# A change to a kernel

A Trainium2 kernel in Tile. Each change is traced through the code before it is run; then its result is given, and at the end why.

## The inputs

From the reference program:

~~~python
D_MODEL = 1024
BATCH = 1
SEQ = 256
DEPTH = 1
D_MIX = D_MODEL
D_CONF = D_MIX // 4
D_ATT = D_MIX // 4
D_SC = D_MIX // 4
D_POOL = D_MIX - D_CONF - D_ATT - D_SC
HEAD_DIM = 64
N_ATT_HEADS = D_ATT // HEAD_DIM
CONF_KERNEL = 31
SC_KERNEL = 3
POOL_WINDOWS = (2, 4, 8, 16)
N_POOL_GROUPS = len(POOL_WINDOWS)
POOL_GROUP_DIM = D_POOL // N_POOL_GROUPS
D_FF = 4 * D_MODEL
D_PLE = 256
Q_BLOCK = 128
EPS = 1e-6
SPLITS = (2 * D_CONF, D_ATT, D_ATT, D_ATT, N_ATT_HEADS, D_SC, D_SC, D_SC, D_POOL)
D_IN = sum(SPLITS)
SPLIT_IDX = tuple(int(s) for s in np.cumsum(SPLITS)[:-1])
DEPTH_2 = 2
N_EVEN = (DEPTH_2 + 1) // 2
N_ODD = DEPTH_2 // 2
ROPE_THETA = 10000.0
MLA_HEADS = 8
MLA_Q_LORA = 384
MLA_KV_LORA = 256
MLA_NOPE = 64
MLA_ROPE = 32
MLA_V = 64
DIFF_HEADS = 4
DIFF_HD = 64
DIFF_V = 2 * DIFF_HD
A_IN = MLA_Q_LORA + MLA_KV_LORA + MLA_ROPE + 2 * DIFF_HEADS * 2 * DIFF_HD + DIFF_HEADS * DIFF_V
A_MIX = MLA_HEADS * MLA_V + DIFF_HEADS * DIFF_V
SSM_HEADS = 8
def setup_inputs(seed=0):
    out = dict(first_inputs(seed))
    for name, value in second_inputs(seed + 1).items():
        if name != "x":
            out[name + "_2"] = value
    return out
def setup_inputs(seed=0):
    import zlib
    import numpy as np
    out = dict(_drawn_inputs(seed))
    spreads = {}
    factors = {'b_forget': 8.0,
     'conf_ln_g': 2.872,
     'conf_ln_b': 7.677,
     'pool_scale': 2.773,
     'g_ple_pre': 5.235,
     'a_q_norm_2': 8.0,
     'a_kv_norm_2': 8.0,
     'a_lq1_2': 5.757,
     'a_lk1_2': 200.0,
     'a_subln_2': 9.11,
     's_conv_b_2': 6.762,
     's_d_2': 200.0,
     's_norm_2': 39.65,
     'h_g_norm_2': 72.714,
     'h_lower_bound_2': 8.0,
     'norm_ffn_2': 5.936,
     'a_lq2_2': 5.433,
     'a_lk2_2': 4.901,
     's_dt_bias_2': 8.0,
     's_a_log_2': 8.0}
    for name, (base, spread) in spreads.items():
        noise = np.random.default_rng([zlib.crc32(name.encode()), seed]).standard_normal(out[name].shape)
        drawn = base * np.exp(spread * noise) if base else spread * noise
        out[name] = jnp.asarray(drawn.astype(out[name].dtype))
    for name, factor in factors.items():
        out[name] = (out[name] * factor).astype(out[name].dtype)
    return out
~~~

## The kernel

This version passes the check below. Parts that the changes do not touch are left out, as marked.

~~~python
from contextlib import ExitStack
import numpy as np
import concourse.bass as bass
import concourse.tile as tile
from concourse import mybir
F32 = mybir.dt.float32
F32R = mybir.dt.float32r
U32 = mybir.dt.uint32
AF = mybir.ActivationFunctionType
ALU = mybir.AluOpType
AX = mybir.AxisListType
P = 128
D = 1024
HD = 512
# ... lines 15 to 26 stand in the diff
def tall(cols, kt, step):
    return [(c, (k, min(k + step, kt))) for c in cols for k in range(0, kt, step)]
def spans(*ends):
# ... lines 30 to 37 stand in the diff
U_ATT = tall(C_ATT, 8, 2)
U_UQ = tall(spans(384, 768), 3, 2)
U_UKV = tall(spans(1024), 2, 1)
# ... lines 41 to 58 left out
class Net:
    def __init__(self, ctx, tc, I, out):
        self.tc, self.nc, self.I, self.out = tc, tc.nc, I, out
        ep = lambda n, b, **k: ctx.enter_context(tc.tile_pool(name=n, bufs=b, **k))
# ... lines 63 to 69 stand in the diff
        for b in range(NB):
# ... lines 71 to 77 stand in the diff
        self.bg = [[], []]
    def late_consts(self):
        nc = self.nc
        self.tri = self.const("tri", [P, P], self.I["c_tri"])
        self.negm = self.const("negm", [P, P], self.I["c_neg"])
        one = self.cst.tile([P, 8], F32, name="one")
        nc.gpsimd.memset(one, 1.0)
        self.ones = one[:, 0:1].to_broadcast([P, P])
        self.mhalf = self.cst.tile([P, 8], F32, name="mhalf")
        nc.gpsimd.memset(self.mhalf, -0.5)
    def const(self, name, shape, src, dt=F32):
# ... lines 89 to 94 left out
    def t(self, tag, shape, dt=F32):
        return self.wk.tile(shape, dt, tag=tag, name=self.name(tag), bufs=self.bufs.get(tag, 1))
    def s(self, n=8, p=P):
        return self.sm.tile([p, n], F32, tag="s", name=self.name("s"))
    def psum(self, tag, shape=(P, 512)):
        return self.ps.tile(list(shape), F32, tag=tag, name=self.name("p" + tag), bufs={"A": 6, "T": 2}[tag])
# ... lines 101 to 105 left out
    def gain(self, name):
        g = self.gp.tile([P, D], F32, tag="g", name=self.name("g"))
        self.nc.sync.dma_start(g, self.I[name].partition_broadcast(P))
        return g
    def pack(self, tag, total, items):
        t = self.t(tag, [P, total])
        o, out = 0, []
        for name, shape, bc in items:
            n = int(np.prod(shape))
            v = t[:, o:o + n]
            o += n
            if name is not None:
                self.nc.sync.dma_start(v, self.I[name].partition_broadcast(P) if bc else self.I[name])
            if len(shape) > 1:
                ax = "abcd"[:len(shape)]
                v = v.rearrange("p (" + " ".join(ax) + ") -> p " + " ".join(ax), **dict(zip(ax, shape)))
            out.append(v)
        assert o <= total, (tag, o, total)
        return out
    def rstd(self, ss, n, N):
        g = self.nc.gpsimd
        m, r = self.s(), self.s()
        g.tensor_scalar(m[:, :n], ss, 1.0 / N, EPS, op0=ALU.mult, op1=ALU.add)
        g.tensor_tensor(r[:, :n], m[:, :n], self.mhalf[:, :n], ALU.pow)
        return r
    def sumsq(self, src, out, scale=1.0):
        j = self.t("t2", [P, src.shape[-1]])
        self.nc.scalar.activation(j, src, AF.Square, scale=scale, accum_out=out)
    def tr4(self, srcs):
        ps = self.psum("T", [P, 4, P])
# ... lines 136 to 142 left out
    def tsplit(self, src, n, hl):
        ps = self.tr4([src[:, i * P:(i + 1) * P] for i in range(n)])
        self.split((hl[0][:, :n, :], hl[1][:, :n, :]), ps[:, :n, :])
# ... lines 146 to 149 left out
    def enter(self, b, h):
        nc = self.nc
# ... lines 152 to 198 stand in the diff
        raw = self.wp.tile([P, SLOT], F32, tag="raw", name=f"raw{i}", bufs=NRAW)
        nc.sync.dma_start(raw[:, :n], src)
        hi = self.wp.tile([P, SLOT], F32R, tag="whi", name=f"whi{i}", bufs=NSPLIT)
# ... lines 202 to 218 left out
    def chunks(self, name, units):
        src = self.I[name]
        o, out = 0, []
        for p in units:
            u = p[-1]
            n = usize(u)
            out.append((src[o:o + P * n].rearrange("(p n) -> p n", p=P), n, p))
            o += P * n
        return out
# ... lines 228 to 291 stand in the diff
    def log1pexp(self, x, n):
        nc = self.nc
        v = nc.vector
        a, u, d, r, z, s2, p, o = (self.s() for _ in range(8))
        v.scalar_tensor_tensor(a[:, :n], x, -1.0, x, op0=ALU.mult, op1=ALU.max)
        nc.scalar.activation(u[:, :n], a[:, :n], AF.Exp, scale=-1.0)
        v.tensor_scalar(d[:, :n], u[:, :n], 2.0, None, op0=ALU.add)
        v.reciprocal(r[:, :n], d[:, :n])
# ... lines 300 to 305 stand in the diff
        v.tensor_tensor(o[:, :n], p[:, :n], z[:, :n], ALU.mult)
        return o
    def soft(self, sc, out, G, scale):
        nc = self.nc
        mx, nm, sm, rs = self.s(), self.s(), self.s(), self.s()
# ... lines 311 to 317 left out
    def keysT(self, S, heads, kb, eng):
        tp = self.tr4([S(h)[:, kb * P:(kb + 1) * P] for h in heads])
# ... lines 320 to 322 left out
    def proj(self, name):
        st = self.st
        def fn(b, pay, w):
            ((c0, c1), (k0, k1)) = pay[0]
            h = c0 // HD
            if k0 == 0:
# ... lines 329 to 335 stand in the diff
        v = nc.vector
        st = self.st
# ... lines 338 to 349 left out
        def conf(b, ps):
# ... lines 351 to 377 left out
            yield
            tp = self.tr4([xn[:, 0:128], xn[:, 128:256]])
# ... lines 380 to 385 stand in the diff
                    nc.tensor.matmul(po[:, m, :], wpw[:, k, m * P:(m + 1) * P], su[:, k, :], start=k == 0, stop=k == 1)
            self.split(self.part(st[b]["ct"][0], 0, 2), po[:, 0:2, :])
        def forget(b, ps):
            c = self.t("t1", [P, 256])
            nc.scalar.activation(c, ps[:, 0:256], AF.Copy, scale=self.R[b])
            st[b]["scc"] = c
# ... lines 392 to 398 stand in the diff
            pc = self.psum("T")
# ... lines 400 to 402 left out
            cq = self.s()
# ... lines 404 to 410 left out
            ckm = self.t("t2", [P, 4, P])
# ... lines 412 to 418 stand in the diff
            q = self.t("t2", [P, 512])
# ... lines 420 to 433 stand in the diff
                w = pss[:, 0:2 * K].rearrange("p (a k) -> p a k", a=2)
                nc.tensor.matmul(w, QT[:, i, :], KTz[:, i, :, 0:K], start=True, stop=True)
                for j in range(2):
                    h = 2 * i + j
                    if b:
                        v.scalar_tensor_tensor(S[:, j, 0:P], w[:, j, 0:P], cq[:, h:h + 1], ck0[:, h, :],
# ... lines 440 to 455 stand in the diff
                for kb in range(b + 1):
                    nc.tensor.matmul(po[o:o + 64, h // 2, :], V[:, kb, h * 64:(h + 1) * 64], PT[kb][:, h, :],
# ... lines 458 to 461 left out
            for g in range(4):
# ... lines 463 to 466 left out
                if b:
# ... lines 468 to 473 stand in the diff
                nc.tensor.matmul(po[o:o + 64, g // 2, :], wpl[o:o + 64, g // 2, :], dT[o:o + 64, g // 2, :],
                                 start=True, stop=True)
            for m in range(2):
                hi, lo = (t[:, 2 + m, :] for t in st[b]["ct"][1])
# ... lines 478 to 480 left out
        def sconv(b, ps):
            tt = self.t("t2", [P, 512])
            v.scalar_tensor_tensor(tt[:, 0:256], ps[:, 0:256], self.R[b], st[b]["scc"], op0=ALU.mult, op1=ALU.mult)
            nc.scalar.activation(tt[:, 256:512], ps[:, 256:512], AF.Copy, scale=self.R[b])
# ... lines 485 to 490 stand in the diff
                v.tensor_scalar(a, cT[:, g, b * P:b * P + P], wsc[:, g, 0:1], None, op0=ALU.mult)
# ... lines 492 to 498 stand in the diff
            (c0, c1), (k0, k1) = pay[0]
# ... lines 500 to 506 left out
            if k1 == 8:
                self.task(b, parts[[c[0] for c in C_IN1].index(c0)](b, ps))
        return fn
# ... lines 510 to 515 stand in the diff
                if k0 == 0:
# ... lines 517 to 528 stand in the diff
                    st[b]["dn", h] = self.psum("A")
                rr = st[b]["r", j]
# ... lines 531 to 537 stand in the diff
        st = self.st
        def fn(b, pay, w):
# ... lines 540 to 560 left out
            if k1 == 8:
                sg = self.t("t2", [P, HD])
# ... lines 563 to 573 stand in the diff
                rr = st[b]["r", j]
                if k0 == 0:
                    st[b]["dn"] = [self.psum("A") for _ in range(2)]
                for h in range(2):
# ... lines 578 to 584 stand in the diff
            ps = st[b]["up"]
# ... lines 586 to 597 stand in the diff
        v = nc.vector
        st = self.st
# ... lines 600 to 602 left out
        DV = self.t("P4b", [P, 2, 512])
        rope, qn, kvn, sub, lv, kpe = self.pack("P6", 1536, [
# ... lines 605 to 642 left out
        def dqk(name):
            def run(b, ps):
                t = self.t("t2", [P, 8, 64])
                rot(t, ps.rearrange("p (n w) -> p n w", n=8), 8, 32, self.R[b], rope[:, b, 64:128], rope[:, b, 128:192])
                yield
                f = t.rearrange("p n w -> p (n w)")
                tp = self.tr4([f[:, i * P:(i + 1) * P] for i in range(4)])
                if name == "q":
                    st[b]["dq"] = self.t("t2", [P, 4, P])
                    nc.scalar.activation(st[b]["dq"], tp, AF.Copy)
# ... lines 653 to 658 stand in the diff
            w = ps[:, 0:G * K].rearrange("p (g k) -> p g k", g=G)
# ... lines 660 to 670 stand in the diff
                                 DKz[:, h, :, 0:K], start=True, stop=True)
# ... lines 672 to 681 stand in the diff
                        nc.tensor.matmul(po[:, i, :], PT[:, 2 * kb + i, :], DV[:, kb, h * P:(h + 1) * P],
                                         start=kb == 0, stop=kb == b)
# ... lines 684 to 701 stand in the diff
            nc.scalar.activation(Q[:, :, 0:64], q[:, :, 0:64], AF.Copy)
            rot(Q[:, :, 64:96], q[:, :, 64:96], 4, 16, 1.0, rope[:, b, 0:32], rope[:, b, 32:64])
            yield
            tp = self.tr4([Q[:, h, :] for h in range(4)])
# ... lines 706 to 708 left out
        def ukv(b, i, ps):
# ... lines 710 to 714 left out
            yield
# ... lines 716 to 721 stand in the diff
            for h0 in range(0, 4, G):
                pss = self.psum("A")
                for h in range(G):
# ... lines 725 to 735 stand in the diff
                for kb in range(b + 1):
# ... lines 737 to 743 stand in the diff
            if name == "in":
                if c0 == 0 and k0 == 0:
                    st[b]["ct"] = [self.xhalf(), self.xhalf()]
                if k0 == 0:
                    st[b]["acc"] = self.psum("A")
                ps = st[b]["acc"][:, :n]
# ... lines 750 to 760 stand in the diff
                if k1 == 3:
# ... lines 762 to 767 stand in the diff
                    self.mm3(st[b]["kv"][h], lambda k: (x[0][:, k, :], x[1][:, k, :]), range(k0, k1), w, 1024, h * HD,
                             h * HD + HD, k0 == 0, k1 == 2)
# ... lines 770 to 772 left out
    def mixer3(self, _):
        nc = self.nc
        v, gp = nc.vector, nc.gpsimd
        st = self.st
# ... lines 777 to 798 left out
        def evict(b, ps):
            t = self.t("t2", [P, 512])
            nc.scalar.activation(t, ps, AF.Copy, scale=self.R[b])
            return [t[:, i * P:(i + 1) * P] for i in range(4)]
# ... lines 803 to 811 stand in the diff
                v.tensor_scalar(T[:, h, :], T[:, h, :], lb[:, 4 + h:5 + h], lb[:, h:h + 1], op0=ALU.mult, op1=ALU.add)
                v.tensor_scalar(k[:, h, :], k[:, h, :], lb[:, 4 + h:5 + h], None, op0=ALU.mult)
# ... lines 814 to 821 stand in the diff
                    nc.tensor.matmul(p[:, h, :], k[:, h, :], q[:, h, :], start=True, stop=True)
                return p
# ... lines 824 to 829 stand in the diff
# ... lines 830 to 834 left out
                t0, t1 = T4[:, :, 0, 0:1], T4[:, :, 1, 0:1]
                v.tensor_tensor(q4[:, :, 1, :], q4[:, :, 1, :], t0.to_broadcast([P, m, n]), ALU.mult)
                gp.tensor_tensor(k4[:, :, 0, :], k4[:, :, 0, :], t1.to_broadcast([P, m, n]), ALU.mult)
# ... lines 838 to 851 stand in the diff
            for h in range(4):
                c = slice(h * P, (h + 1) * P)
# ... lines 854 to 856 left out
            o = self.t("t2", [P, 4, P])
            nc.scalar.activation(o, p, AF.Copy)
# ... lines 859 to 865 stand in the diff
        def hg(b, ps):
# ... lines 867 to 873 stand in the diff
                t = evict(b, ps)
                yield
                tp = self.tr4(t)
                gs = slice(4 * half, 4 * half + 4)
                nc.scalar.activation(XB[:, gs, b, 3:], tp, AF.Copy)
                if b == 0:
                    nc.scalar.activation(XB[:, gs, 1, 0:3], tp[:, :, P - 3:], AF.Copy)
                c = self.t("t2", [P, 4, P])
                for i in range(4):
                    g = 4 * half + i
                    a = c[:, i, :]
# ... lines 885 to 893 stand in the diff
                    nc.scalar.activation(st[b]["xs"], tp.rearrange("p a b -> p (a b)"), AF.Copy)
                    return
                pcb = self.psum("T", [P, 4, P])
                for g in range(2):
                    nc.tensor.matmul(pcb[:, g, :], c[:, g, :], c[:, 2 + g, :], start=True, stop=True)
                st[b]["cbm"] = self.t("t1", [P, 2, P])
                v.tensor_tensor(st[b]["cbm"], pcb[:, 0:2, :], self.tri.unsqueeze(1).to_broadcast([P, 2, P]), ALU.mult)
                if b == 0:
                    gp.tensor_copy(B0, c[:, 0:2, :])
                else:
                    p2 = self.psum("T", [P, 4, P])
                    for g in range(2):
# ... lines 906 to 911 stand in the diff
            nc.scalar.activation(z[:, 0:256], ps[:, 0:256], AF.Silu, scale=self.R[b])
# ... lines 913 to 919 stand in the diff
            gp.memset(ap[:, 8:], 0.0)
            v.tensor_tensor(ap[:, 0:8], dt, ah, ALU.mult)
            p = self.psum("T", [P, 4, P])
# ... lines 923 to 938 stand in the diff
                E = self.t("t2", [P, 4, P])
# ... lines 940 to 943 left out
# ... lines 944 to 949 stand in the diff
# ... lines 950 to 972 left out
        def fin(b, ps):
# ... lines 974 to 990 stand in the diff
            if c0 == 0 and k0 == 0:
                st[b]["ct"] = [self.xhalf(), self.xhalf()]
            if k0 == 0:
                st[b]["acc"] = self.psum("A")
            ps = st[b]["acc"][:, :n]
            self.mm3(ps, self.xof(b), range(k0, k1), w, n, 0, n, k0 == 0, k1 == 8)
# ... lines 997 to 1004 stand in the diff
# ... lines 1005 to 1015 left out
def _chunks(w, units):
    out = []
    for (n0, n1), (k0, k1) in units:
        c = w[k0 * P:k1 * P, n0:n1].reshape(k1 - k0, P, n1 - n0)
        out.append(c.transpose(1, 0, 2).reshape(-1))
    return out
# ... lines 1022 to 1051 left out
def prepare(inp):
    a = {k: np.asarray(v) for k, v in inp.items()}
    o = _consts()
    cat = lambda parts: np.concatenate(parts)
# ... lines 1056 to 1058 left out
    ix = np.r_[0:512, 1796:2052, 1280:1284, 512:1024, 1024:1280, 2052:2308, 1284:1796]
    o["w_in"] = cat(_chunks(w[:, ix], U_IN1))
    o["w_out"] = cat(_chunks(a["w_out"][0], U_SQ))
# ... lines 1062 to 1072 stand in the diff
    for l in range(2):
        o[f"w_ffn2_{l}"] = cat([_chunks(a[names[u[0]]][l], u[2:])[0] for u in ffn2_units()])
# ... lines 1075 to 1091 left out
def kernel(**inputs):
# ... lines 1093 to 1096 left out
    I = {k: nc.dram_tensor(f"in_{k}", v.shape, mybir.dt.from_np(v.dtype), kind="ExternalInput").ap()
# ... lines 1098 to 1103 left out
~~~

## The check

Each version is built for the chip and then run in the instruction-level simulator with its race detector on. The run must end, and the outputs must be finite and agree with the reference within bounds. A version can fail by a data race, a semaphore race, a deadlock, NaN or inf, wrong values, a read of memory that it has not written, or a refusal by the build. The simulator fills memory that was never written with NaN and refuses most reads of bytes that still belong to an earlier tile. Tile gives a tile its slot at its first write; tiles of one tag take their slots in the order in which the code first writes them, while other ready work may be reordered; a deadlock over slots is found when the kernel is built. The race detector takes semaphore waits and drains, with what follows from them, as order. Queue order serves between TensorE's matmuls and transposes, except in the row-tile case below; on another engine it does not order a compute instruction's write after an earlier compute instruction's read, whatever the distance. It also counts as data races, when nothing orders them, two engines on one PSUM bank and 32-partition quadrant, reads included; two matmuls from different row tiles of one tiling mode into one bank and quadrant; and two Pool instructions in which different Q7 cores both read or both write the same 16 partitions, the cores being counted from each operand's start partition. A wait on an engine's compute instruction covers its earlier compute instructions. Most reads of SBUF or PSUM bytes last written under another tensor's name are refused, padding included.

## Change 1, to the kernel above

~~~diff
--- before.py
+++ after.py
@@ -15,12 +15,11 @@
 NB = 2
 EPS = 1e-6
 SLOT = 1024
-NSPLIT = 10
+NSPLIT=7
 NRAW = 4
-LAG = 6
-PUMP = 1
+LAG=4
 XBUFS = 6
-T2BUFS = 12
+T2BUFS=22
 T1BUFS = 8
 def usize(u):
     return (u[0][1] - u[0][0]) * (u[1][1] - u[1][0])
@@ -30,8 +29,8 @@
     return list(zip((0,) + ends[:-1], ends))
 C_IN1 = spans(512, 772, 1284, 1796, 2308)
 C_SQ = spans(512, 1024)
-C_ATT = spans(384, 672, 1184, 1696, 2208)
-C_REC = spans(512, 1024, 1536, 2048, 2560, 2824, 3080, 3592)
+C_ATT = spans(288, 672, 1184, 1696, 2208)
+C_REC = spans(264, 776, 1288, 1800, 2312, 2824, 3080, 3592)
 U_IN1 = tall(C_IN1, 8, 2)
 U_SQ = tall(C_SQ, 8, 2)
 U_PP = tall(spans(1024), 2, 1)
@@ -63,7 +62,7 @@
         self.cst, self.wp, self.hp = ep("cst", 1), ep("wp", 1), ep("hp", 1)
         self.xp, self.gp, self.wk, self.sm = ep("xp", XBUFS), ep("gp", 2), ep("wk", 1), ep("sm", 48)
         self.ps = ep("ps", 1, space=bass.MemoryType.PSUM)
-        self.bufs = {"t2": T2BUFS, "t1": T1BUFS}
+        self.bufs = {"t2": T2BUFS, "t1": T1BUFS, "PT": 2}
         self.n = 0
         nc = self.nc
         self.H = [self.hp.tile([P, D], F32, name=f"H{b}") for b in range(NB)]
@@ -71,7 +70,7 @@
             for h in range(2):
                 c = slice(h * HD, (h + 1) * HD)
                 nc.sync.dma_start(self.H[b][:, c], I["x"][b * P:(b + 1) * P, c])
-        self.g_in = self.gain(LAYERS[0][1])
+        self.g_first = self.gain(LAYERS[0][1])
         self.ident = self.const("ident", [P, P], I["c_ident"])
         self.X = [[None, None], [None, None]]
         self.R, self.SS, self.Q = [None, None], [None, None], [None, None]
@@ -152,47 +151,49 @@
         c = slice(h * HD, (h + 1) * HD)
         if h == 0:
             self.SS[b] = self.s()
-        if self.last:
-            self.sumsq(self.H[b][:, c], self.SS[b][:, h:h + 1])
-        else:
+        li = self.li[b] + 1
+        g = self.gi[li]
+        last = li == self.total_layers
+        if not last:
             xg = self.t("t2", [P, HD])
-            nc.vector.tensor_tensor(xg, self.H[b][:, c], self.g_in[:, c], ALU.mult)
+            nc.vector.tensor_tensor(xg, self.H[b][:, c], g[:, c], ALU.mult)
+            yield
             self.X[b][h] = self.xhalf()
             self.tsplit(xg, 4, self.X[b][h])
-            self.sumsq(self.H[b][:, c], self.SS[b][:, h:h + 1])
+        self.sumsq(self.H[b][:, c], self.SS[b][:, h:h + 1])
         if h == 1:
             ss = self.SS[b]
             nc.gpsimd.tensor_tensor(ss[:, 2:3], ss[:, 0:1], ss[:, 1:2], ALU.add)
             self.R[b] = self.rstd(ss[:, 2:3], 1, D)[:, 0:1]
-            if self.last:
+            if last:
                 for i in range(2):
                     k = slice(i * HD, (i + 1) * HD)
                     y = self.t("t2", [P, HD])
-                    nc.vector.scalar_tensor_tensor(y, self.H[b][:, k], self.R[b], self.g_in[:, k],
-                                                   op0=ALU.mult, op1=ALU.mult)
+                    nc.vector.scalar_tensor_tensor(y, self.H[b][:, k], self.R[b], g[:, k], op0=ALU.mult, op1=ALU.mult)
                     nc.sync.dma_start(self.out[b * P:(b + 1) * P, k], y)
+            yield
     def residual(self, b, h, src):
-        with self.tc.high_priority():
-            c = slice(h * HD, (h + 1) * HD)
-            self.nc.vector.tensor_tensor(self.H[b][:, c], src, self.H[b][:, c], ALU.add)
-            self.enter(b, h)
+        c = slice(h * HD, (h + 1) * HD)
+        self.nc.vector.tensor_tensor(self.H[b][:, c], src, self.H[b][:, c], ALU.add)
+        yield from self.enter(b, h)
     def postnorm(self, b, h, src):
         nc = self.nc
-        with self.tc.high_priority():
-            if h == 0:
-                self.Q[b] = self.s(), src
-            ss, s0 = self.Q[b]
-            self.sumsq(src, ss[:, h:h + 1])
-            if h == 0:
-                return
-            nc.gpsimd.tensor_tensor(ss[:, 2:3], ss[:, 0:1], ss[:, 1:2], ALU.add)
-            r = self.rstd(ss[:, 2:3], 1, D)
-            for i, p in enumerate((s0, src)):
-                c = slice(i * HD, (i + 1) * HD)
-                y = self.t("t2", [P, HD])
-                nc.vector.scalar_tensor_tensor(y, p, r[:, 0:1], self.g_out[:, c], op0=ALU.mult, op1=ALU.mult)
-                nc.vector.tensor_tensor(self.H[b][:, c], self.H[b][:, c], y, ALU.add)
-                self.enter(b, i)
+        if h == 0:
+            self.Q[b] = self.s(), src
+        ss, s0 = self.Q[b]
+        self.sumsq(src, ss[:, h:h + 1])
+        if h == 0:
+            return
+        nc.gpsimd.tensor_tensor(ss[:, 2:3], ss[:, 0:1], ss[:, 1:2], ALU.add)
+        r = self.rstd(ss[:, 2:3], 1, D)
+        g = self.go[self.li[b]]
+        yield
+        for i, p in enumerate((s0, src)):
+            c = slice(i * HD, (i + 1) * HD)
+            y = self.t("t2", [P, HD])
+            nc.vector.scalar_tensor_tensor(y, p, r[:, 0:1], g[:, c], op0=ALU.mult, op1=ALU.mult)
+            nc.vector.tensor_tensor(self.H[b][:, c], self.H[b][:, c], y, ALU.add)
+            yield from self.enter(b, i)
     def load(self, i):
         nc = self.nc
         src, n = self.units[i][1:3]
@@ -228,64 +229,70 @@
     def task(self, b, gen):
         if next(gen, self) is not self:
             self.bg[b].append(gen)
-    def pump(self, b, n):
-        q = self.bg[b]
-        while q and n > 0:
-            if next(q[0], self) is self:
-                q.pop(0)
-            else:
-                n -= 1
+    def pump(self, b):
+        self.bg[b] = [g for g in self.bg[b] if next(g, self) is not self]
     def build(self, phases=99):
         layers = LAYERS[:phases]
-        self.units, ranges = [], []
+        self.units, self.bound = [], set()
         for li, (meth, pre, post, name, units, pool) in enumerate(layers):
-            a = len(self.units)
+            self.bound.add(len(self.units))
             for k, (src, n, pay) in enumerate(self.chunks(name, units)):
                 self.units.append((li, src, n, pay, bool(pool) and k % pool == pool - 1))
-            ranges.append((a, len(self.units)))
-        self.w, self.st = {}, [dict(), dict()]
-        ld, pos = 0, [0, 0]
-        self.last = False
-        def loads(k=0):
+        self.w, self.st, self.made = {}, [dict(), dict()], {}
+        self.gi, self.go = {0: self.g_first}, {}
+        total = len(self.units)
+        pos, freed, ld = [0, 0], 0, 0
+        lay = [-1, -1]
+        def loads(upto):
             nonlocal ld
-            while ld < len(self.units) and ld < min(pos[1] + NSPLIT, 10 ** 9 if k == 0 else k):
+            while ld < min(total, upto):
                 self.load(ld)
                 ld += 1
+        def blocked(b):
+            return pos[b] in self.bound and bool(self.bg[b])
         def step(b):
-            loads()
             i = pos[b]
-            li, src, n, pay = self.units[i][:4]
-            fns[b](b, pay, self.w[i])
+            li = self.units[i][0]
+            if lay[b] != li:
+                lay[b] = li
+                keep = self.st[b].get("ct")
+                self.st[b].clear()
+                self.st[b]["ct"] = keep
+                if b == 0:
+                    self.ahead(layers, li)
+            self.li[b] = li
+            self.made[li](b, self.units[i][3], self.w[i])
             pos[b] += 1
-            self.pump(b, PUMP)
-            self.pump(1 - b, PUMP)
         loads(3)
-        with self.tc.high_priority():
-            self.late_consts()
+        self.late_consts()
+        self.li = [-1, -1]
+        self.total_layers = len(layers)
+        for b in range(NB):
+            for h in range(2):
+                for _ in self.enter(b, h):
+                    pass
+        self.setup(layers, 0)
+        while pos[1] < total:
+            loads(freed + NSPLIT)
+            freed = pos[1]
+            can0 = pos[0] < min(total, ld) and not blocked(0)
+            can1 = pos[1] < pos[0] and not blocked(1)
+            if can1 and (pos[0] - pos[1] >= LAG or not can0):
+                step(1)
+            elif can0:
+                step(0)
             for b in range(NB):
-                for h in range(2):
-                    self.enter(b, h)
-        self.made = {}
-        fns = [None, None]
-        self.setup(layers, 0)
-        for li, (meth, pre, post, name, units, pool) in enumerate(layers):
-            a, z = ranges[li]
-            self.last = li + 1 >= len(layers)
-            self.g_out = self.gain(post) if post else None
-            nxt = layers[li + 1][1] if not self.last else "norm_final_2"
-            if nxt:
-                self.g_in = self.gain(nxt)
-            fns = [self.made[li]] * 2
-            for i in range(a, z):
-                step(0)
-                if i == a + 1:
-                    self.setup(layers, li + 1)
-                if i - LAG >= a:
-                    step(1)
-            self.pump(0, 10 ** 9)
-            while pos[1] < z:
-                step(1)
-            self.pump(1, 10 ** 9)
+                self.pump(b)
+        while self.bg[0] or self.bg[1]:
+            for b in range(NB):
+                self.pump(b)
+    def ahead(self, layers, li):
+        if layers[li][2]:
+            self.go[li] = self.gain(layers[li][2])
+        nxt = layers[li + 1][1] if li + 1 < len(layers) else "norm_final_2"
+        if nxt:
+            self.gi[li + 1] = self.gain(nxt)
+        self.setup(layers, li + 1)
     def setup(self, layers, li):
         if li < len(layers):
             self.made[li] = getattr(self, layers[li][0])(*layers[li][3:4])
@@ -300,6 +307,7 @@
         v.tensor_tensor(z[:, :n], u[:, :n], r[:, :n], ALU.mult)
         v.tensor_tensor(s2[:, :n], z[:, :n], z[:, :n], ALU.mult)
         v.tensor_scalar(p[:, :n], s2[:, :n], 1.0 / 17, None, op0=ALU.mult)
+        yield
         for k in (15, 13, 11, 9, 7, 5, 3):
             v.scalar_tensor_tensor(p[:, :n], p[:, :n], 1.0 / k, s2[:, :n], op0=ALU.add, op1=ALU.mult)
         v.tensor_scalar(p[:, :n], p[:, :n], 2.0, 2.0, op0=ALU.mult, op1=ALU.add)
@@ -329,7 +337,7 @@
                 st[b]["o"] = self.psum("A")
             self.mm3(st[b]["o"], self.xof(b, st[b]["ct"]), range(k0, k1), w, HD, 0, HD, k0 == 0, k1 == 8)
             if k1 == 8:
-                (self.postnorm if self.g_out is not None else self.residual)(b, h, st[b]["o"])
+                self.task(b, (self.postnorm if self.li[b] in self.go else self.residual)(b, h, st[b]["o"]))
         return fn
     def mixer1(self, _):
         nc = self.nc
@@ -380,6 +388,7 @@
             su = self.t("t1", [P, 2, P])
             for g in range(2):
                 nc.scalar.activation(su[:, g, :], tp[:, g, :], AF.Silu, scale=lng[:, g:g + 1], bias=lnb[:, g:g + 1])
+            yield
             po = self.psum("T", [P, 4, P])
             for m in range(2):
                 for k in range(2):
@@ -392,7 +401,7 @@
             f = self.s()
             v.scalar_tensor_tensor(f[:, 0:4], ps[:, 256:260], self.R[b], bfg, op0=ALU.mult, op1=ALU.add)
             yield
-            l = self.log1pexp(f[:, 0:4], 4)
+            l = yield from self.log1pexp(f[:, 0:4], 4)
             lf = lf0 if b == 0 else self.s()
             v.scalar_tensor_tensor(lf[:, 0:4], f[:, 0:4], 0.0, l[:, 0:4], op0=ALU.min, op1=ALU.subtract)
             yield
@@ -412,7 +421,8 @@
             v.tensor_tensor(ckm, pk, self.negm.unsqueeze(1).to_broadcast([P, 4, P]), ALU.subtract)
             if b == 0:
                 nc.scalar.activation(ck0, pk, AF.Copy)
-            st[b]["cq"], st[b]["ckm"] = cq, ckm
+            st[b]["cq", b], st[b]["ckm"] = cq, ckm
+            yield
         def qk(b, ps):
             r8 = self.s()
             nc.gpsimd.tensor_scalar(r8[:, 0:1], self.R[b], 0.125, None, op0=ALU.mult)
@@ -420,14 +430,17 @@
             nc.scalar.activation(q[:, 0:256], ps[:, 0:256], AF.Copy, scale=r8[:, 0:1])
             nc.scalar.activation(q[:, 256:512], ps[:, 256:512], AF.Copy, scale=self.R[b])
             yield
+            while ("cq", b) not in st[b]:
+                yield
             tp = self.tr4([q[:, i * P:(i + 1) * P] for i in range(4)])
             QT = self.t("t1", [P, 2, P])
             nc.scalar.activation(QT, tp[:, 0:2, :], AF.Copy)
             v.tensor_copy(KTz[0:64, :, 0, b * P:(b + 1) * P], tp[0:64, 2:4, :])
             v.tensor_copy(KTz[64:128, :, 1, b * P:(b + 1) * P], tp[64:128, 2:4, :])
             K = (b + 1) * P
-            cq, ckm = st[b]["cq"], st[b]["ckm"]
-            st[b]["S"] = []
+            cq, ckm = st[b]["cq", b], st[b]["ckm"]
+            yield
+            SS = []
             for i in range(2):
                 pss = self.psum("A")
                 S = self.t("t2", [P, 2, K])
@@ -440,16 +453,22 @@
                                                op0=ALU.add, op1=ALU.subtract)
                     v.scalar_tensor_tensor(S[:, j, b * P:K], w[:, j, b * P:K], cq[:, h:h + 1], ckm[:, h, :],
                                            op0=ALU.add, op1=ALU.subtract)
+                yield
                 rs = self.soft(S, S, 2, 1.0)
                 for j in range(2):
                     v.tensor_scalar(S[:, j, :], S[:, j, :], rs[:, j:j + 1], None, op0=ALU.mult)
-                st[b]["S"].append(S)
-                yield
+                SS.append(S)
+                yield
+            st[b]["S"] = SS
         def vpool(b, ps):
             nc.scalar.activation(V[:, b, :], ps, AF.Copy, scale=self.R[b])
             yield
+            while "S" not in st[b]:
+                yield
+            yield
             S = st[b]["S"]
             PT = [self.keysT(lambda h: S[h // 2][:, h % 2, :], range(4), kb, "av"[kb]) for kb in range(b + 1)]
+            yield
             po = self.psum("T", [P, 4, P])
             for h in range(4):
                 o = (h % 2) * 64
@@ -468,6 +487,7 @@
                     nc.tensor.matmul(dst, V[:, 0, vs], band[:, 2, g, :], start=False, stop=True)
             dT = self.t("t1", [P, 2, P])
             nc.scalar.activation(dT, pd[:, 0:2, :], AF.Copy)
+            yield
             po = self.psum("T", [P, 4, P])
             for g in range(4):
                 o = (g % 2) * 64
@@ -485,6 +505,8 @@
             yield
             tp = self.tr4([tt[:, i * P:(i + 1) * P] for i in range(4)])
             nc.scalar.activation(cT[:, :, 2 + b * P:2 + (b + 1) * P], tp[:, 0:2, :], AF.Copy)
+            bT = self.t("t1", [P, 2, P])
+            nc.scalar.activation(bT, tp[:, 2:4, :], AF.Copy)
             acc = self.t("t1", [P, 2, P])
             for g in range(2):
                 a = acc[:, g, :]
@@ -492,7 +514,8 @@
                 for j in range(1, 3):
                     v.scalar_tensor_tensor(a, cT[:, g, b * P + j:b * P + j + P], wsc[:, g, j:j + 1], a,
                                            op0=ALU.mult, op1=ALU.add)
-            v.tensor_tensor(acc, tp[:, 2:4, :], acc, ALU.mult)
+            yield
+            v.tensor_tensor(acc, bT, acc, ALU.mult)
             self.split(self.part(st[b]["ct"][1], 0, 2), acc)
         parts = (conf, forget, qk, vpool, sconv)
         def fn(b, pay, w):
@@ -510,6 +533,14 @@
     def ffn1(self, _):
         nc = self.nc
         st = self.st
+        def act(b, j, ps):
+            y = self.t("t2", [P, HD])
+            nc.scalar.activation(y, ps, AF.Relu, scale=self.R[b])
+            nc.scalar.activation(y, y, AF.Square)
+            yield
+            rr = self.t("t2", [P, 4, P], F32R), self.t("t2", [P, 4, P], F32R)
+            self.tsplit(y, 4, rr)
+            st[b]["r", j] = rr
         def fn(b, pay, w):
             kind, j, ((c0, c1), (k0, k1)) = pay
             if kind == "up":
@@ -517,12 +548,7 @@
                     st[b]["up"] = self.psum("A")
                 self.mm3(st[b]["up"], self.xof(b), range(k0, k1), w, HD, 0, HD, k0 == 0, k1 == 8)
                 if k1 == 8:
-                    y = self.t("t2", [P, HD])
-                    nc.scalar.activation(y, st[b]["up"], AF.Relu, scale=self.R[b])
-                    nc.scalar.activation(y, y, AF.Square)
-                    rr = self.t("t2", [P, 4, P], F32R), self.t("t2", [P, 4, P], F32R)
-                    self.tsplit(y, 4, rr)
-                    st[b]["r", j] = rr
+                    self.task(b, act(b, j, st[b]["up"]))
             else:
                 h = c0 // HD
                 if k0 == 0:
@@ -531,7 +557,7 @@
                 self.mm3(st[b]["dn", h], lambda k: (rr[0][:, k - 4 * j, :], rr[1][:, k - 4 * j, :]), range(k0, k1), w,
                          HD, 0, HD, k0 == 0, k1 == 32)
                 if k1 == 32:
-                    self.postnorm(b, h, st[b]["dn", h])
+                    self.task(b, self.postnorm(b, h, st[b]["dn", h]))
         return fn
     def ple(self, _):
         nc = self.nc
@@ -563,11 +589,19 @@
                 nc.scalar.activation(sg, st[b]["acc"], AF.Sigmoid, scale=self.R[b])
                 h = c0 // HD
                 nc.vector.tensor_tensor(sg, st[b]["pp"][h], sg, ALU.mult)
-                self.postnorm(b, h, sg)
+                self.task(b, self.postnorm(b, h, sg))
         return fn
     def ffn2(self, _):
         nc = self.nc
         st = self.st
+        def act(b, j, ps):
+            y = self.t("t2", [P, HD])
+            nc.scalar.activation(y[:, 0:256], ps[:, 0, :], AF.Silu, scale=self.R[b])
+            nc.vector.scalar_tensor_tensor(y[:, 256:512], ps[:, 1, :], self.R[b], y[:, 0:256], op0=ALU.mult, op1=ALU.mult)
+            yield
+            rr = self.t("t1", [P, 2, P], F32R), self.t("t1", [P, 2, P], F32R)
+            self.tsplit(y[:, 256:512], 2, rr)
+            st[b]["r", j] = rr
         def fn(b, pay, w):
             kind, j, ((c0, c1), (k0, k1)) = pay
             if kind == "dn":
@@ -578,7 +612,7 @@
                     self.mm3(st[b]["dn"][h], lambda k: (rr[0][:, k - 2 * j, :], rr[1][:, k - 2 * j, :]), range(k0, k1), w,
                              1024, h * HD, h * HD + HD, k0 == 0, k1 == 22)
                     if k1 == 22:
-                        self.residual(b, h, st[b]["dn"][h])
+                        self.task(b, self.residual(b, h, st[b]["dn"][h]))
                 return
             if kind == "gate" and k0 == 0:
                 st[b]["up"] = self.psum("A", [P, 2, 256])
@@ -586,12 +620,7 @@
             self.mm3(ps[:, int(kind == "up"), :], self.xof(b), range(k0, k1), w, 256, 0, 256, k0 == 0, k1 == 8)
             if kind == "gate" or k1 < 8:
                 return
-            y = self.t("t2", [P, HD])
-            nc.scalar.activation(y[:, 0:256], ps[:, 0, :], AF.Silu, scale=self.R[b])
-            nc.vector.scalar_tensor_tensor(y[:, 256:512], ps[:, 1, :], self.R[b], y[:, 0:256], op0=ALU.mult, op1=ALU.mult)
-            rr = self.t("t1", [P, 2, P], F32R), self.t("t1", [P, 2, P], F32R)
-            self.tsplit(y[:, 256:512], 2, rr)
-            st[b]["r", j] = rr
+            self.task(b, act(b, j, ps))
         return fn
     def mixer2(self, _):
         nc = self.nc
@@ -653,6 +682,7 @@
                 else:
                     v.tensor_copy(DKz[0:64, :, 0, b * P:(b + 1) * P], tp[0:64, :, :])
                     nc.scalar.activation(DKz[64:128, :, 1, b * P:(b + 1) * P], tp[64:128, :, :], AF.Copy)
+                    st[b]["dk"] = 1
             return run
         def probs(b, ps, G, scale):
             K = (b + 1) * P
@@ -660,11 +690,12 @@
             v.tensor_tensor(w[:, :, b * P:K], w[:, :, b * P:K], self.negm.unsqueeze(1).to_broadcast([P, G, P]), ALU.add)
             S = self.t("t2", [P, G, K])
             return S, self.soft(w, S, G, scale)
-        def diff(b, ps):
-            nc.scalar.activation(DV[:, b, :], ps, AF.Copy, scale=self.R[b])
+        def dsc(b):
+            while "dq" not in st[b] or "dk" not in st[b]:
+                yield
             yield
             K = (b + 1) * P
-            od = self.t("t2", [P, 4, P])
+            st[b]["ds"] = []
             for h in range(4):
                 pss = self.psum("A")
                 nc.tensor.matmul(pss[:, 0:2 * K].rearrange("p (g k) -> p g k", g=2), st[b]["dq"][:, h, :],
@@ -672,10 +703,22 @@
                 S, rs = probs(b, pss, 2, 64 ** -0.5)
                 r2 = self.s()
                 nc.gpsimd.tensor_tensor(r2[:, 0:1], rs[:, 1:2], lam[:, 1:2], ALU.mult)
-                PT = self.t("t2", [P, 4, P])
+                yield
+                yield
+                PT = self.t("PT", [P, 4, P])
                 tp = self.tr4([S[:, i, kb * P:(kb + 1) * P] for kb in range(b + 1) for i in range(2)])
                 m = 2 * (b + 1)
                 self.copy("av"[h % 2], PT[:, :m, :], tp[:, :m, :])
+                st[b]["ds"].append((PT, rs, r2))
+                yield
+        def diff(b, ps):
+            nc.scalar.activation(DV[:, b, :], ps, AF.Copy, scale=self.R[b])
+            yield
+            od = self.t("t2", [P, 4, P])
+            for h in range(4):
+                while len(st[b]["ds"]) <= h:
+                    yield
+                PT, rs, r2 = st[b]["ds"][h]
                 po = self.psum("T", [P, 4, P])
                 for i in range(2):
                     for kb in range(b + 1):
@@ -684,18 +727,22 @@
                 t = self.t("t1", [P, P])
                 nc.scalar.activation(t, po[:, 1, :], AF.Copy, scale=r2[:, 0:1])
                 v.scalar_tensor_tensor(od[:, h, :], po[:, 0, :], rs[:, 0:1], t, op0=ALU.mult, op1=ALU.add)
-                yield
+                if h % 2:
+                    yield
             ss = self.s()
             for h in range(4):
                 self.sumsq(od[:, h, :], ss[:, h:h + 1])
             r = self.rstd(ss[:, 0:4], 4, P)
+            yield
             for h in range(4):
                 v.scalar_tensor_tensor(od[:, h, :], od[:, h, :], r[:, h:h + 1], sub, op0=ALU.mult, op1=ALU.mult)
+            yield
             yield
             tp = self.tr4([od[:, h, :] for h in range(4)])
             hi, lo = st[b]["ct"][1]
             nc.scalar.activation(hi, tp, AF.Copy, scale=0.8)
             v.scalar_tensor_tensor(lo, tp, 0.8, hi.bitcast(F32), op0=ALU.mult, op1=ALU.subtract)
+            yield
         def uq(b, i, ps):
             q = ps.rearrange("p (h e) -> p h e", e=96)
             Q = self.t("t2", [P, 4, 96])
@@ -716,6 +763,9 @@
             tp = self.tr4([Kt[:, h, :] for h in range(4)])
             self.copy("av"[i], KT[:, 4 * i:4 * i + 4, b * P:(b + 1) * P], tp[0:96])
             yield
+            while ("q", i) not in st[b]:
+                yield
+            yield
             K = (b + 1) * P
             G = 4 // (b + 1)
             S = []
@@ -725,11 +775,14 @@
                     nc.tensor.matmul(pss[:, h * K:(h + 1) * K], st[b]["q", i][:, h0 + h, :], KT[:, 4 * i + h0 + h, 0:K],
                                      start=True, stop=True)
                 s, rs = probs(b, pss, G, 96 ** -0.5)
+                yield
                 for h in range(G):
                     v.tensor_scalar(s[:, h, :], s[:, h, :], rs[:, h:h + 1], None, op0=ALU.mult)
                     S.append(s[:, h, :])
                 yield
+            yield
             PT = [self.keysT(lambda h: S[h], range(4), kb, "av"[kb]) for kb in range(b + 1)]
+            yield
             po = self.psum("T", [P, 4, P])
             for h in range(4):
                 o = (h % 2) * 64
@@ -737,7 +790,7 @@
                     nc.tensor.matmul(po[o:o + 64, h // 2, :], V[:, kb, 4 * i + h, :], PT[kb][:, h, :],
                                      start=kb == 0, stop=kb == b)
             self.split(self.part(st[b]["ct"][0], 2 * i, 2 * i + 2), po[:, 0:2, :])
-        parts = (cqn, ckvn, dqk("q"), dqk("k"), diff)
+        parts = (ckvn, cqn, dqk("k"), dqk("q"), diff)
         def fn(b, pay, w):
             name, i, ((c0, c1), (k0, k1)) = pay
             n = c1 - c0
@@ -750,11 +803,13 @@
                 self.mm3(ps, self.xof(b), range(k0, k1), w, n, 0, n, k0 == 0, k1 == 8)
                 if k1 == 8:
                     self.task(b, parts[i](b, ps))
+                    if i == 3:
+                        self.task(b, dsc(b))
             elif name == "uq":
                 if k0 == 0:
                     st[b]["acc"] = self.psum("A")
                     while "cq" not in st[b]:
-                        self.pump(b, 1)
+                        self.pump(b)
                 ps = st[b]["acc"][:, :n]
                 x = st[b]["cq"]
                 self.mm3(ps, lambda k: (x[0][:, k, :], x[1][:, k, :]), range(k0, k1), w, n, 0, n, k0 == 0, k1 == 3)
@@ -762,6 +817,8 @@
                     self.task(b, uq(b, i, ps))
             else:
                 if k0 == 0:
+                    while "ckv" not in st[b]:
+                        self.pump(b)
                     st[b]["kv"] = [self.psum("A") for _ in range(2)]
                 x = st[b]["ckv"]
                 for h in range(2):
@@ -803,9 +860,11 @@
         def hf(b, ps):
             t = evict(b, ps)
             yield
-            q, k, T, sT = self.pack("P8b", 2048, [(None, (4, P), 0)] * 4)
+            q, k, T, sT = self.pack("P8b", 2048, [(None, (4, P), 0)] * 4) if b == 0 else (
+                self.t("t2", [P, 4, P]) for _ in range(4))
             st[b]["hg"] = q, k, T, sT
             tp = self.tr4(t)
+            st[b]["f"] = 1
             nc.scalar.activation(T, tp, AF.Sigmoid)
             nc.scalar.activation(k, tp, AF.Sigmoid, scale=-1.0)
             for h in range(4):
@@ -814,8 +873,11 @@
         def hq(b, ps):
             t = evict(b, ps)
             yield
+            while "f" not in st[b]:
+                yield
             q, k, T, sT = st[b]["hg"]
             nc.scalar.activation(q, self.tr4(t), AF.Silu)
+            yield
             def scores(k):
                 p = self.psum("A", [P, 4, P])
                 for h in range(4):
@@ -824,6 +886,7 @@
             p = scores(k)
             v.tensor_tensor(sT, p, self.ident.unsqueeze(1).to_broadcast([P, 4, P]), ALU.mult)
             v.tensor_tensor(q, q, T, ALU.mult)
+            yield
             flat = lambda a: a.rearrange("p h t -> p (h t)")
             for i in range(7):
                 n = 1 << i
@@ -838,14 +901,19 @@
                 if i < 6:
                     gp.tensor_tensor(t0, t0, t1, ALU.mult)
                 yield
+                yield
             if b == 0:
                 gp.tensor_copy(K0, k)
             else:
                 p = scores(K0)
                 st[b]["sO"] = self.t("t2", [P, 4, P])
                 nc.scalar.activation(st[b]["sO"], p, AF.Copy)
+            st[b]["lv"] = 1
         def hi(b, ps):
             nc.scalar.activation(V[:, b, :], ps, AF.Copy, scale=self.R[b])
+            yield
+            while "lv" not in st[b]:
+                yield
             yield
             sT = st[b]["hg"][3]
             p = self.psum("T", [P, 4, P])
@@ -859,7 +927,9 @@
             ss = self.s()
             for h in range(4):
                 self.sumsq(o[:, h, :], ss[:, h:h + 1])
+            yield
             r = self.rstd(ss[:, 0:4], 4, P)
+            yield
             for h in range(4):
                 v.scalar_tensor_tensor(o[:, h, :], o[:, h, :], r[:, h:h + 1], hgn, op0=ALU.mult, op1=ALU.mult)
             st[b]["o4"] = o
@@ -867,7 +937,10 @@
             g = self.t("t2", [P, 512])
             nc.scalar.activation(g, ps, AF.Silu, scale=self.R[b])
             yield
+            while "o4" not in st[b]:
+                yield
             v.tensor_tensor(g, g, st[b]["o4"].rearrange("p a b -> p (a b)"), ALU.mult)
+            yield
             self.tsplit(g, 4, st[b]["ct"][1])
         def conv(half):
             def run(b, ps):
@@ -885,9 +958,9 @@
                     v.tensor_scalar(a, XB[:, g, b, 0:P], cw[:, g, 0:1], cb[:, g:g + 1], op0=ALU.mult, op1=ALU.add)
                     for j in range(1, 4):
                         v.scalar_tensor_tensor(a, XB[:, g, b, j:j + P], cw[:, g, j:j + 1], a, op0=ALU.mult, op1=ALU.add)
-                    if i % 2:
-                        yield
+                    yield
                 nc.scalar.activation(c, c, AF.Silu)
+                yield
                 if half == 0:
                     tp = self.tr4([c[:, i, :] for i in range(4)])
                     st[b]["xs"] = self.t("t2", [P, 512])
@@ -906,6 +979,7 @@
                         nc.tensor.matmul(p2[:, g, :], B0[:, g, :], c[:, 2 + g, :], start=True, stop=True)
                     st[b]["cbo"] = self.t("t1", [P, 2, P])
                     nc.scalar.activation(st[b]["cbo"], p2[:, 0:2, :], AF.Copy)
+                st[b]["cbd"] = 1
             return run
         def ssd(b, ps):
             z = st[b]["z"] = self.t("t2", [P, 512])
@@ -913,7 +987,7 @@
             xd, dt = self.s(), self.s()
             v.scalar_tensor_tensor(xd, ps[:, 256:264], self.R[b], dtb, op0=ALU.mult, op1=ALU.add)
             yield
-            l = self.log1pexp(xd, 8)
+            l = yield from self.log1pexp(xd, 8)
             v.scalar_tensor_tensor(dt, xd, 0.0, l, op0=ALU.max, op1=ALU.add)
             yield
             ap = self.t("t1", [P, P])
@@ -923,16 +997,21 @@
             nc.tensor.matmul(p[:, 0, :], ap, self.tri, start=True, stop=True)
             AT = self.t("t1", [P, P])
             nc.scalar.activation(AT, p[:, 0, :], AF.Copy)
+            yield
             p2 = self.psum("T", [P, 4, P])
             nc.tensor.transpose(p2[:, 0, :], AT, self.ident)
             Aq = self.s()
             v.tensor_copy(Aq, p2[:, 0, 0:8])
+            while "xs" not in st[b]:
+                yield
             xs = st[b]["xs"].rearrange("p (h e) -> p h e", e=64)
             xh = self.t("t2", [P, 8, 64])
             gp.tensor_tensor(xh, xs, dt.unsqueeze(2).to_broadcast([P, 8, 64]), ALU.mult)
             xf = xh.rearrange("p h e -> p (h e)")
             y = self.t("t2", [P, 8, 64])
             gp.tensor_tensor(y, xs, dsk.unsqueeze(2).to_broadcast([P, 8, 64]), ALU.mult)
+            while "cbd" not in st[b]:
+                yield
             dc = self.s()
             for g in range(2):
                 pb = self.psum("A", [P, 4, P])
@@ -944,6 +1023,7 @@
                 if b == 0:
                     v.tensor_tensor(dc[:, 4 * g:4 * g + 4], pb[:, :, P - 1], Aq[:, 4 * g:4 * g + 4], ALU.subtract)
                 nc.scalar.activation(E, E, AF.Exp)
+                yield
                 v.tensor_tensor(E, E, st[b]["cbm"][:, g, :].unsqueeze(1).to_broadcast([P, 4, P]), ALU.mult)
                 yield
                 py = self.psum("A", [P, 2, 2, P])
@@ -974,17 +1054,24 @@
             z = st[b]["z"]
             nc.scalar.activation(z[:, 256:512], ps, AF.Silu, scale=self.R[b])
             yield
+            while "y" not in st[b]:
+                yield
+            yield
             y = st[b]["y"]
             gp.tensor_tensor(y, y, z, ALU.mult)
+            yield
             ss = self.s()
             for g in range(2):
                 self.sumsq(y[:, g * 256:(g + 1) * 256], ss[:, g:g + 1])
             r = self.rstd(ss[:, 0:2], 2, 256)
+            yield
             for g in range(2):
                 c = slice(g * 256, (g + 1) * 256)
                 v.scalar_tensor_tensor(y[:, c], y[:, c], r[:, g:g + 1], snm[:, c], op0=ALU.mult, op1=ALU.mult)
+            yield
             self.tsplit(y, 4, st[b]["ct"][0])
-        parts = (hf, hq, hi, conv(0), conv(1), ssd, fin, hg)
+            yield
+        parts = (ssd, hf, hq, conv(0), conv(1), hi, fin, hg)
         def fn(b, pay, w):
             (c0, c1), (k0, k1) = pay[0]
             n = c1 - c0
@@ -997,8 +1084,8 @@
             if k1 == 8:
                 self.task(b, parts[[c[0] for c in C_REC].index(c0)](b, ps))
         return fn
-W_ATT = [("in", i, u) for i, c in enumerate(C_ATT) for u in tall([c], 8, 2)]
-W_ATT += [("uq", u[0][0] // 384, u) for u in U_UQ] + [("ukv", 0, u) for u in U_UKV]
+W_ATT = [[("in", i, u) for u in tall([c], 8, 2)] for i, c in enumerate(C_ATT)]
+W_ATT = sum(W_ATT[:3], []) + [("ukv", 0, u) for u in U_UKV] + [("uq", u[0][0] // 384, u) for u in U_UQ] + sum(W_ATT[3:], [])
 W_PLE = [("proj", u) for u in U_PP] + [("gate", u) for u in U_SQ]
 one = lambda us: [(u,) for u in us]
 LAYERS = [
@@ -1062,11 +1149,12 @@
     f = [_chunks(a["w_up" if u[0] == "up" else "w_down"][0], u[2:])[0] for u in ffn1_units()]
     o["w_ffn1"] = cat(f)
     o["w_ple"] = cat(_chunks(a["w_ple_proj"][0], U_PP) + _chunks(a["w_ple_gate"][0], U_SQ))
-    o["w_attn"] = cat(_chunks(a["a_w_in_2"][0], U_ATT) + _chunks(a["a_w_uq_2"][0], U_UQ)
-                      + _chunks(a["a_w_ukv_2"][0], U_UKV))
+    ix = np.r_[384:672, 0:384, 1184:1696, 672:1184, 1696:2208]
+    m = {"in": a["a_w_in_2"][0][:, ix], "uq": a["a_w_uq_2"][0], "ukv": a["a_w_ukv_2"][0]}
+    o["w_attn"] = cat([_chunks(m[u[0]], u[2:])[0] for u in W_ATT])
     o["w_attn_out"] = cat(_chunks(a["a_w_out_2"][0], U_SQ))
     w = a["s_w_in_2"][0]
-    ix = np.r_[2056:2568, 1544:2056, 2568:3080, 512:1024, 1024:1536, 0:256, 1536:1544, 256:512, 3080:3592]
+    ix = np.r_[0:256, 1536:1544, 2056:2568, 1544:2056, 512:1024, 1024:1536, 2568:3080, 256:512, 3080:3592]
     o["w_rec"] = cat(_chunks(w[:, ix], U_REC))
     o["w_rec_out"] = cat(_chunks(a["s_w_out_2"][0], U_SQ))
     names = {"gate": "ffn_gate_2", "up": "ffn_up_2", "dn": "ffn_down_2"}
~~~

### Trace

1. Hunks in order.
 - Constants: NSPLIT 10→7, LAG 6→4, PUMP dropped, T2BUFS 12→22.
 - C_ATT and C_REC are re-cut to 288/384 and 264-first.
 - Tag "PT" gets 2 slots.
 - `g_in`/`g_out` become `gi`/`go` per layer (pool gp, 2 slots).
 - `enter`, `residual`, `postnorm` and `log1pexp` become generators; high_priority is removed.
 - `pump` advances every task by one yield.
 - `build` becomes one loop that lets b=0 enter a layer while b=1 is still in the one before. `ahead` loads gains and sets up the next layer.
 - mixer1 keys "cq", b; `bT` is added in tag t1.
 - ffn1/ffn2 get `act` tasks.
 - mixer2 splits `dsc` from `diff`, with new part and unit order.
 - mixer3 gets flags, t2 tiles for b=1, and new part order.
 - `prepare` permutes columns.

2. Space. Three fewer hi slots of 1024 fp32 save 3·4096 = 12288 bytes; the lo split is in left-out lines, and at the same depth the saving is 24576. Ten more t2 slots of 2048 bytes cost 20480, and PT costs 2·2048 = 4096, so 24576. The growth is zero if lo follows NSPLIT. The lo line is unseen, so this is not a finding.

3. Do the columns match the parts? For attention, `ix = np.r_[384:672, 0:384, 1184:1696, 672:1184, 1696:2208]` has widths 288, 384, 512, 512, 512 and ends 288, 672, 1184, 1696, 2208. The parts are ckvn, cqn, k, q, diff; they agree. For rec, 256+8 = 264 is ssd; then 2056 hf, 1544 hq, 512 conv0, 1024 conv1, 2568 hi, 256 fin (2824→3080), 3080 hg. These agree with C_REC. Chunk order comes from W_ATT in `prepare`, and `fn` dispatches on the same triples.

4. Schedule of a layer. b0 takes units 0..3 at iterations 0..3, then the two alternate: b0 unit n at 3+2(n-3), b1 unit n at 4+2n, so b1 is 7 iterations behind from unit 3. When b0 reaches the bound with tasks open, `blocked(0)` holds it and b1 steps every iteration; b1's last unit then runs 4 iterations after b0's. Generators advance equally, so b1 trails by at least 4. Does any b1 read precede the b0 write in code? KTz, ck0, V, KT, DKz, K0, B0 and XB[:, :, 1, 0:3] are all written by b0's task at an equal or earlier yield. With b0 pumped first, the writes come first.

5. State clearing. `self.st[b].clear()` runs at the first step of a layer, reached only with `bg[b]` empty, and "ct" is kept for proj. The stale "S", "f", "lv" and "o4" flags vanish with it. `self.li[b]` changes only at that step too, so a late `enter` still sees `li[b] + 1`. At the last layer `gi[self.total_layers]` is norm_final_2.

6. Missing keys. `act` sets `st[b]["r", j]` on its second advance. `task` makes the first and the pump at the end of the same iteration makes the second, so it exists before b steps again. In diff, `st[b]["ds"]` is read without a test. dsc is queued at q's last unit, passes its wait on that iteration's pump and sets "ds" on pump 2; diff comes at least four b-steps later. The read is safe.

7. PT has 2 slots shared by both halves; can it lock? Let t0 be b0's last q unit.
 - dsc reaches its PT tiles on pumps 4, 7, 10, 13, iterations t0+3, +6, +9, +12.
 - b0's last v unit is t0+8, and on that pump diff takes h=0 and h=1, so PT0 and PT1 have all readers before PT2 is made. On t0+9 dsc makes PT2 and diff, later in the list, reads it.
 - b1's q unit is at t0+7, so PT0' is at t0+10; only it is live. PT3 at t0+12 is read by diff in the same pump.
 - b1 now steps every iteration, so diff' begins at t0+12 and reads PT0'. PT1' comes at t0+13 and is read at once.
 At most two are live and each third tile follows its predecessor's last reader in code. No cycle.

8. Weights. `loads(freed + NSPLIT)` loads unit u only with u-7 < freed, and freed is b1's position an iteration earlier, so the slot's last reader is already in code. b0 runs at most 4 or 5 ahead, below 7.

9. Gains. Entering ffn1, b0 issues go[2] and gi[3] into two slots that b1 still needs as go[1] and gi[2]. The sync queue may stall there. b1's remaining units are below pos[0], and b0 can only be there with `pos[0] < ld`, so their loads stand before the gain. The stall ends.

10. PSUM A, six slots. ffn1 peaks at dn 2 + up 1 per half, 6. Across ffn1→ple b1 holds 2 and b0 holds at most an assumed pp 2 + acc 1. Across proj the counts are lower. Task heads read `ps` before their first printed yield in forget, qk, vpool, ssd and fin.

11. t2, 22 slots, worst in mixer3. Near iteration 46 b0 holds at most z, xh, y, E, c, o plus one. b1 holds at most z, four hg tiles, sO, xs, xh, y, c and one scratch. That is about 18, under 22. The t1 tag gains bT, released when acc is multiplied.

12. X halves, 6 slots. X0 and X1 take 4. In mixer3 fin's half makes 5 for b0, and hg's follows X0's last matmul. In mixer1 both conf halves make 6. A seventh, from vpool, waits only for matmuls that go to A, while holding one T slot. In mixer2 the tags of cq and ckv are in left-out lines; if they share these slots, each is freed by ukv or uq matmuls that need A only.

13. hf for b=1 uses fresh t2 tiles: T and k are filled by Sigmoid, q by Silu, sT by the ident product, each over [P,4,P] before reading. bT is filled by one activation. No unwritten bytes; new operands are SBUF or one PSUM input, legal for their engines.

14. Python progress. Every wait flag is set by a task or unit that steps still reach, since blocking is only at bounds. "ckv" and "cq" waits pump tasks already queued.

15. Weighing. No printed line fails. The riskiest new access is the two-slot PT ring across halves, closed by diff reading `st[b]["ds"][h]` before the `self.t("PT", ...)` after the next one. A slot deadlock through left-out lines is the remaining risk; the forecast is a pass.

Verdict before the run: it passes the check (chance of passing: 73 in 100).

### Result

The version passed the check.

## Why change 1 passed

A near version deadlocked:

~~~text
DeadlockException: Deadlock detected!
Tile P8b_896_6873 (needed by I-6879, InstActivation from kernel.py::867) is waiting for a slot of tag 'P8b' of pool 'wk' (bufs=1); all of that tag's slots are held by P8b_886_6766.
Tile whi221_7115 (needed by I-7117, InstActivation from kernel.py::204) is waiting for a slot of tag 'whi' of pool 'wp' (bufs=7); all of that tag's slots are held by whi214_6843, whi215_6861, whi216_6905, whi217_6944, whi218_6974, whi219_7004, whi220_7063.
Tile pT_910_7042 (needed by I-7043, InstMatmult from kernel.py::137) is waiting for a slot of tag 'T' of pool 'ps' (bufs=2); all of that tag's slots are held by pT_897_6874, pT_907_7016.
[cut]
~~~

From that version to this one:

~~~diff
--- before.py
+++ after.py
@@ -861,5 +861,6 @@
             t = evict(b, ps)
             yield
-            q, k, T, sT = self.pack("P8b", 2048, [(None, (4, P), 0)] * 4)
+            q, k, T, sT = self.pack("P8b", 2048, [(None, (4, P), 0)] * 4) if b == 0 else (
+                self.t("t2", [P, 4, P]) for _ in range(4))
             st[b]["hg"] = q, k, T, sT
             tp = self.tr4(t)
~~~

It could most easily have broken at the one-slot tag `P8b` in `hf`. The near version packs it for both halves. Half 0's `sT`, a view of that tile, is last read by `hi`. The change moves `hi` from third to sixth part: units 20–23, against 4–7 for `hf`. When half 1 has stepped its last `hf` unit its position is 8, so `loads(freed + NSPLIT)` covers only units below 15. Half 0's `hi` weights therefore need half 1 to go on past its own `hf`.

The message shows this: `P8b_896_6873`, wanted by an activation, waits behind `P8b_886_6766`. `pT_897_6874`, the next name, is likely that `hf`'s `tr4` bank, kept because its Sigmoid has nowhere to write. Another `T` tile then waits, and `whi221_7115` waits on seven held slots. The list is cut, so the links between are likely only.

The `else` branch gives half 1 four `t2` tiles, so its Sigmoid need not wait for half 0's `P8b` tile. In the kernel before the change `hi` was units 8–11 and `NSPLIT = 10` let loads reach below 14 once half 1 had stepped `hf`. The rule is the code's slot counts plus the message.

On a chip. No chip run of this version is shown, and a pass in the simulator leaves that open.

The trace in hindsight. The forecast was right, but the trace missed the place most at risk. Step 13 saw that "hf for b=1 uses fresh t2 tiles" yet tested only unwritten bytes and operand legality; step 15 named the PT ring. Step 14 covers Python waits, not slots.
False: step 8, "b0 runs at most 4 or 5 ahead, below 7". With `blocked(1)` true, half 0 steps while `pos[0] < ld`, so up to 7 ahead. Its slot conclusion survives, since u-7 < freed. Step 4's fixed schedule is false for the same reason: in a layer that half 0 enters while half 1 is blocked, such as the proj after mixer2, half 0 can take units 0..6 before half 1 takes one, and after ffn2's short residual tasks the halves alternate across the bound, so half 1's last unit runs 7 iterations behind, not 4; its "at least 4" still holds.
Step 7's PT pumps recount correctly. Step 2's lo depth, step 9's `go[1]`, step 10's "assumed pp 2" and step 12's cq/ckv tags rest on left-out lines; step 11's 18 is an estimate. The result settles that no slot deadlock follows.

To carry over. When two staggered halves share a one-slot tile and a change reorders the parts, find the unit of the tile's last reader and check that its weights can load before the second half must get past its own allocation.
